# Reordering the tensor-engine products of the slab pair that runs behind a norm: held-back low-part products for one norm and a lagged middle product for another

A Trainium2 kernel in raw Bass, reviewed for correctness before it was run.

## The reference

~~~python
import jax, jax.numpy as jnp
from jax import lax
import numpy as np
D_MODEL = 1024
BATCH = 1
SEQ = 512
DEPTH = 2
GRID_W = 64
CTX_LEN = 256
MIX_WIDTH = D_MODEL
RET_WIDTH = MIX_WIDTH // 2
RET_HEADS = 8
RET_HEAD_DIM = RET_WIDTH // RET_HEADS
FOURIER_WIDTH = MIX_WIDTH // 4
FOURIER_GROUPS = 4
CONV_WIDTH = MIX_WIDTH // 4
CONV_GROUPS = 4
CHUNK = 128
ROPE_BASE = 10000.0
FFN_HIDDEN = ((8 * D_MODEL // 3 + 127) // 128) * 128
EPS = 1e-6
Q0 = 0
K0 = Q0 + RET_WIDTH
V0 = K0 + RET_WIDTH
G0 = V0 + RET_WIDTH
F0 = G0 + RET_WIDTH
CB0 = F0 + FOURIER_WIDTH
CC0 = CB0 + CONV_WIDTH
CH0 = CC0 + CONV_WIDTH
IN_WIDTH = CH0 + CONV_WIDTH
kernel_name = 'hybrid_retention_fourier_shortconv_dit'
def rmsnorm(x, g=None):
    xf = x.astype(jnp.float32)
    y = xf * lax.rsqrt(jnp.mean(xf * xf, axis=-1, keepdims=True) + EPS)
    if g is not None:
        y = y * g.astype(jnp.float32)
    return y.astype(x.dtype)
def dwconv3(x, w):
    xp = jnp.pad(x, ((0, 0), (1, 1), (0, 0)))
    return xp[:, :-2] * w[0] + xp[:, 1:-1] * w[1] + xp[:, 2:] * w[2]
def axial_rope(T):
    rows = T // GRID_W
    row = jnp.repeat(jnp.arange(rows, dtype=jnp.float32), GRID_W)
    col = jnp.tile(jnp.arange(GRID_W, dtype=jnp.float32), rows)
    n_freq = RET_HEAD_DIM // 4
    freq = ROPE_BASE ** (-jnp.arange(n_freq, dtype=jnp.float32) / n_freq)
    ang = jnp.concatenate([row[:, None] * freq, col[:, None] * freq], axis=-1)
    return jnp.cos(ang)[None, :, None, :], jnp.sin(ang)[None, :, None, :]
def apply_rope(t, cos, sin):
    half = t.shape[-1] // 2
    t1, t2 = t[..., :half], t[..., half:]
    return jnp.concatenate([t1 * cos - t2 * sin, t1 * sin + t2 * cos], axis=-1)
def _to_chunks(t):
    B, T, H, d = t.shape
    return t.reshape(B, T // CHUNK, CHUNK, H, d)
def _state_decay(log_decay):
    i = jnp.arange(CHUNK, dtype=jnp.float32)
    zeta = jnp.exp(log_decay[:, None] * (CHUNK - 1.0 - i))
    return zeta, jnp.exp(log_decay * CHUNK)
def _chunk_states(kc, vc, log_decay, init):
    zeta, chunk_decay = _state_decay(log_decay)
    u = jnp.einsum('bnjhd,hj,bnjhe->nbhde', kc, zeta, vc)
    def step(state, u_n):
        return chunk_decay[None, :, None, None] * state + u_n, state
    final, prev = lax.scan(step, init, u)
    return prev, final
def retention_scan(q, k, v, log_decay, init):
    B, T, H, d = q.shape
    i = jnp.arange(CHUNK, dtype=jnp.float32)
    diff = i[:, None] - i[None, :]
    intra = jnp.where(diff >= 0, jnp.exp(log_decay[:, None, None] * jnp.maximum(diff, 0.0)), 0.0)
    xi = jnp.exp(log_decay[:, None] * (i + 1.0))
    qc, kc, vc = _to_chunks(q), _to_chunks(k), _to_chunks(v)
    scores = jnp.einsum('bnihd,bnjhd->bnhij', qc, kc) * intra
    o_intra = jnp.einsum('bnhij,bnjhe->bnihe', scores, vc)
    prev, final = _chunk_states(kc, vc, log_decay, init)
    o_cross = jnp.einsum('bnihd,hi,nbhde->bnihe', qc, xi, prev)
    return (o_intra + o_cross).reshape(B, T, H, d), final
def fourier_mix(f):
    B, T, Cf = f.shape
    fg = f.astype(jnp.float32).reshape(B, T, FOURIER_GROUPS, Cf // FOURIER_GROUPS)
    out = jnp.fft.fft2(fg, axes=(1, 3), norm='ortho').real
    return out.reshape(B, T, Cf).astype(f.dtype)
def _heads(a, B, T):
    return a.astype(jnp.float32).reshape(B, T, RET_HEADS, RET_HEAD_DIM)
def token_mixers(p, log_decay_f, log_decay_b, init_f, init_b, conv_w, rope):
    B, T, _ = p.shape
    q = _heads(p[..., Q0:K0], B, T)
    k = _heads(p[..., K0:V0], B, T) * RET_HEAD_DIM ** -0.5
    v = _heads(p[..., V0:G0], B, T)
    if rope is not None:
        cos, sin = rope
        q = apply_rope(q, cos, sin)
        k = apply_rope(k, cos, sin)
    o_f, s_f = retention_scan(q, k, v, log_decay_f, init_f)
    o_b, s_b = retention_scan(q[:, ::-1], k[:, ::-1], v[:, ::-1], log_decay_b, init_b)
    o = o_f + o_b[:, ::-1]
    o = o * lax.rsqrt(jnp.mean(o * o, axis=-1, keepdims=True) + EPS)
    ret = o.reshape(B, T, RET_WIDTH).astype(p.dtype) * jax.nn.silu(p[..., G0:F0])
    four = fourier_mix(p[..., F0:CB0])
    conv = p[..., CB0:CC0] * dwconv3(p[..., CC0:CH0] * p[..., CH0:IN_WIDTH], conv_w)
    return jnp.concatenate([ret, four, conv], axis=-1), s_f, s_b
def conv_ffn(h, w_up, w_conv, w_down):
    u = dwconv3(h @ w_up, w_conv)
    val, gate = jnp.split(u, 2, axis=-1)
    return (val * jax.nn.silu(gate)) @ w_down
def setup_inputs(seed: int = 0) -> dict:
    key = jax.random.key(seed)
    ks = jax.random.split(key, 14)
    f32 = jnp.float32
    def nrm(k, shape, scale):
        return jax.random.normal(k, shape, f32) * scale
    base = np.log(2.0 ** (5.0 + np.arange(RET_HEADS)) - 1.0).astype(np.float32)
    return {
        'x': nrm(ks[0], (BATCH, SEQ, D_MODEL), 1.0),
        'c': nrm(ks[1], (BATCH, D_MODEL), 1.0),
        'ctx': nrm(ks[2], (BATCH, CTX_LEN, D_MODEL), 1.0),
        'c_ctx': nrm(ks[3], (D_MODEL,), 1.0),
        'w_mod': nrm(ks[4], (DEPTH, D_MODEL, 6 * D_MODEL), D_MODEL ** -0.5),
        'b_mod': nrm(ks[5], (DEPTH, 6 * D_MODEL), 0.02),
        'w_in': nrm(ks[6], (DEPTH, D_MODEL, IN_WIDTH), D_MODEL ** -0.5),
        'ret_decay_logit': jnp.asarray(base) + nrm(ks[7], (DEPTH, 2, RET_HEADS), 0.1),
        'mix_conv_w': nrm(ks[8], (DEPTH, 3, CONV_WIDTH), 3 ** -0.5),
        'w_out': nrm(ks[9], (DEPTH, MIX_WIDTH, D_MODEL), MIX_WIDTH ** -0.5),
        'ffn_w_up': nrm(ks[10], (DEPTH, D_MODEL, 2 * FFN_HIDDEN), D_MODEL ** -0.5),
        'ffn_conv_w': nrm(ks[11], (DEPTH, 3, 2 * FFN_HIDDEN), 3 ** -0.5),
        'ffn_w_down': nrm(ks[12], (DEPTH, FFN_HIDDEN, D_MODEL), FFN_HIDDEN ** -0.5),
        'final_norm_g': 1.0 + nrm(ks[13], (D_MODEL,), 0.05),
    }
def reference(x, c, ctx, c_ctx, w_mod, b_mod, w_in, ret_decay_logit, mix_conv_w, w_out,
              ffn_w_up, ffn_conv_w, ffn_w_down, final_norm_g):
    B, T, _ = x.shape
    Bc, Lc, _ = ctx.shape
    rope = axial_rope(T)
    zero_state = jnp.zeros((Bc, RET_HEADS, RET_HEAD_DIM, RET_HEAD_DIM), jnp.float32)
    silu_c = jax.nn.silu(c)
    silu_cc = jax.nn.silu(c_ctx)
    for l in range(DEPTH):
        last = l == DEPTH - 1
        sh1, sc1, g1, sh2, sc2, g2 = jnp.split((silu_c @ w_mod[l] + b_mod[l])[:, None, :], 6, axis=-1)
        csh1, csc1, cg1, csh2, csc2, cg2 = jnp.split(silu_cc @ w_mod[l] + b_mod[l], 6)
        log_decay = jax.nn.log_sigmoid(ret_decay_logit[l].astype(jnp.float32))
        hc = rmsnorm(ctx) * (1 + csc1) + csh1
        if last:
            kv = hc @ w_in[l][:, K0:G0]
            kc = _heads(kv[..., :RET_WIDTH], Bc, Lc) * RET_HEAD_DIM ** -0.5
            vc = _heads(kv[..., RET_WIDTH:], Bc, Lc)
            st_f = _chunk_states(_to_chunks(kc), _to_chunks(vc), log_decay[0], zero_state)[1]
            st_b = _chunk_states(_to_chunks(kc[:, ::-1]), _to_chunks(vc[:, ::-1]), log_decay[1], zero_state)[1]
        else:
            y_c, st_f, st_b = token_mixers(hc @ w_in[l], log_decay[0], log_decay[1],
                                           zero_state, zero_state, mix_conv_w[l], None)
        hx = rmsnorm(x) * (1 + sc1) + sh1
        y_x, _, _ = token_mixers(hx @ w_in[l], log_decay[0], log_decay[1],
                                 st_f, st_b, mix_conv_w[l], rope)
        x = x + g1 * (y_x @ w_out[l])
        x = x + g2 * conv_ffn(rmsnorm(x) * (1 + sc2) + sh2, ffn_w_up[l], ffn_conv_w[l], ffn_w_down[l])
        if not last:
            ctx = ctx + cg1 * (y_c @ w_out[l])
            ctx = ctx + cg2 * conv_ffn(rmsnorm(ctx) * (1 + csc2) + csh2, ffn_w_up[l], ffn_conv_w[l], ffn_w_down[l])
    return rmsnorm(x, final_norm_g)
_drawn_inputs = setup_inputs
def setup_inputs(seed=0):
    import zlib
    import numpy as np
    out = dict(_drawn_inputs(seed))
    spreads = {}
    factors = {}
    for name, (base, spread) in spreads.items():
        noise = np.random.default_rng([zlib.crc32(name.encode()), seed]).standard_normal(out[name].shape)
        drawn = base * np.exp(spread * noise) if base else spread * noise
        out[name] = __import__('jax').numpy.asarray(drawn.astype(out[name].dtype))
    for name, factor in factors.items():
        out[name] = (out[name] * factor).astype(out[name].dtype)
    return out
~~~

## The kernel before

This version passed the check below.

Parts that the change does not touch are left out, as marked.

~~~python
import concourse.bass as bass
from concourse import mybir
from concourse.alu_op_type import AluOpType as ALU
import numpy as np
P = 128
T, C = 512, 256
TC = T + C
D = 1024
KB = D // P
DEPTH = 2
H, HD = 8, 64
HB = H * HD // P
CH = 128
NLC, NCC = T // CH, C // CH
FB = 256 // P
FG = 64
HID = 2816
NHB = HID // P
GROUPS = [8, 7, 7]
HALF = TC // 2
BANK = 512
EPS = 1e-6
GRID_W = 64
ROPE_BASE = 10000.0
SH1, SC1, G1, SH2, SC2, G2 = range(6)
START_SLOTS = 6
CG = 32
def start_place(b):
    return b if b < START_SLOTS else b - START_SLOTS + 2
Y_ORDER = [6, 7, 0, 1, 2, 3, 4, 5]
NLF = NLC // 2
def dft_slabs(layer):
    return NLF + (NCC if layer == 0 else 0)
def stream_plan():
    at, plan = 0, {}
    for l in range(DEPTH):
        for name, n in (("kvq", 3 * HB), ("cch", 2 * FB), ("cbf", 2 * FB), ("g", HB),
                        ("dft", dft_slabs(l)), ("out", KB)):
            plan[l, name] = at
            at += n
        for g, n in enumerate(GROUPS):
            plan[l, "up", g] = at
            at += 2 * n
            plan[l, "down", g] = at
            at += KB
    plan["end"] = at
    return plan
PLAN = stream_plan()
K_SLABS, V_SLABS, Q_SLABS = [0, 1, 2, 4], [3, 5, 7, 9], [6, 8, 10, 11]
def k_slab(l, j):
    return PLAN[l, "kvq"] + K_SLABS[j]
def v_slab(l, j):
    return PLAN[l, "kvq"] + V_SLABS[j]
def q_slab(l, j):
    return PLAN[l, "kvq"] + Q_SLABS[j]
def slab_blocks(s):
    for l in range(DEPTH):
        for g, n in enumerate(GROUPS):
            if PLAN[l, "down", g] <= s < PLAN[l, "down", g] + KB:
                return n
    return KB
def narrow(s):
    return PLAN[0, "dft"] + NLF <= s < PLAN[0, "dft"] + NLF + NCC
def split_ready(s, half):
    if type(s) is int and s == 0:
        return 2 + 4 * half
    if type(s) is int and s == 1:
        return 4 + 4 * half
    return 4 * s + 2 + 2 * half
def pair_uses(s):
    return (s - sum(dft_slabs(l) for l in range(DEPTH) if PLAN[l, "dft"] < s)) // 2
MOD_ORDER = ([(0, k, b) for k in (SC1, SH1, G1, SH2, SC2, G2) for b in range(KB)]
             + [(1, k, b) for k in (SC1, SH1, G1, SH2, SC2, G2) for b in range(KB)])
MOD_START = 2 * KB
NORMS = ["n2_0", "n1_1", "n2_1", "final"]
def group_tokens(a, b):
    return (b - a) // (P // CG)
def norm_parts(name):
    return [(0, 0, T), (1, T, TC)] if name in NORMS[:2] else [(0, 0, C), (0, C, T)]
POOL_LOWS = ([5, 6, 7], [1, 3, 5])
POOL_LOWS_ALL = sum(len(ks) for ks in POOL_LOWS)
HIGH_LAG, LOW_LAG = 1, 6
SUMS_BEHIND, ROOTS_BEHIND = (0, 2), (0, 5)
SECOND_LAG = 3
NT = 5
SUMS_AT, ROOTS_AT = 5, 3
def pool_lows_before(name, part, k):
    return POOL_LOWS_ALL * NORMS.index(name) + part * len(POOL_LOWS[0]) + len([j for j in POOL_LOWS[part] if j < k])
def low_ready(norms, pool_low, name, part, k):
    if k in POOL_LOWS[part]:
        return pool_low, pool_lows_before(name, part, k) + 1
    first = part * (KB - len(POOL_LOWS[0]))
    return norms[name]["h_ready"], first + len([j for j in range(k + 1) if j not in POOL_LOWS[part]])
MODS_UNIT = [2, 2, 2, 2, 4, 4, 0, 0]
MODS_SLAB = {2: 2, 6: 2, 7: 2, 9: 2, 10: 2, 11: 2, 12: 2, 13: 2}
MODS_KVQ = sum(MODS_UNIT)
MODS_FIRST_OUT = [2, 2, 2, 2]
MODS_LAST = 2
MODS_AT = {PLAN[0, "up", g] + 2 * i + 1: 1 for g in (0, 1) for i in range(GROUPS[g])}
MODS_AT.update({PLAN[0, "up", 2] + 2 * i + 1: 1 for i in range(0, GROUPS[2], 2)})
MODS_AT.update({PLAN[0, "down", g] + j: n for g, pair in ((0, (2, 1)), (1, (2, 1)), (2, (2, 1)))
                for j in range(KB - 2 * (g == 2)) for n in (pair[j % 2],)})
EARLY_LOWS = KB - FB
HIGH_BEHIND = {0: [(0, 0)], 2: [(0, 1)], 3: [(1, 0), (1, 1)]}
def out_front(s):
    for l in range(DEPTH):
        if PLAN[l, "out"] <= s < PLAN[l, "out"] + 2:
            return True
    return False
def front_highs(s, half):
    l = int(s >= PLAN[1, "kvq"])
    return 4 * l + 2 * (s - PLAN[l, "out"]) + half + 1
VALUES_EARLY = 2
KEYS_EARLY = 4
MIXER_LEAD = KB
MIXER_TAIL = 4
STATE_SHARE = 2
MOD_KIND = [SC1, SH1, G1, SH2, SC2, G2]
def mod_col(l, kind, b=0):
    return (l * 6 + MOD_KIND.index(kind)) * KB + b
def mod_streams(col):
    return 1 if col >= mod_col(DEPTH - 1, G1) else 2
def retention_plan(l):
    c0, c1 = NLC, NLC + 1
    items = [("state", (c0, None, 4), (c1, None, 4)), ("state", (c1, 4, 0), (c0, 4, 3))]
    if l == 0:
        items += [("chunk", c0, T, slice(HD, P), 4), ("chunk", c1, T + CH, slice(0, HD), 4)]
    pairs = [("state", (c, c, c + 1), (NLC - 1 - c, NLC - 1 - c, NLC - 2 - c)) for c in range(NLC - 1)]
    chunk = [("chunk", c, c * CH, slice(0, P), c) for c in range(NLC)]
    return items + [pairs[0], pairs[1], chunk[1], pairs[2], chunk[2], chunk[0], chunk[3]]
def states_ready(n):
    return 2 * n - 1 if n else 0
def state_bank(n):
    return 2 if n == 2 else 3
def state_first(plan, i):
    return next((item[0] for item in plan[i + 1:] if item[0] in ("state", "roots")), None) == "state"
def query_directions(rows):
    return [d for d in range(2) if rows.start <= HD * d < rows.stop]
def mixer_plan(l):
    order = retention_plan(l)
    chunks = [item for item in order if item[0] == "chunk"]
    states = [item for item in order if item[0] == "state"]
    steps = [states[:2]]
    states = states[2:]
    if l:
        steps.append([states.pop(0)])
    for n, item in enumerate(chunks):
        if n == 0:
            steps.append([("scores",) + item[1:]] + ([states.pop(0)] if l else []))
        steps.append([("out",) + item[1:]] + ([states.pop(0)] if states else []))
        steps.append(([("scores",) + chunks[n + 1][1:]] if n + 1 < len(chunks) else []) + [("sums",) + item[1:]])
        steps.append([("roots",) + item[1:]])
    tiles = [("tile", phase, j, k) for phase, n in (("cch", 2 * FB), ("cbf", 2 * FB), ("g", HB))
             for j in range(n) for k in range(KB)]
    plan, used = tiles[:MIXER_LEAD], MIXER_LEAD
    spread, shares = len(tiles) - MIXER_LEAD - MIXER_TAIL, [STATE_SHARE if s[0][0] == "state" else 1 for s in steps]
    for n, step in enumerate(steps):
        upto = MIXER_LEAD + spread * sum(shares[:n + 1]) // sum(shares)
        plan += tiles[used:upto] + step
        used = upto
    half = MIXER_TAIL // 2
    return plan + tiles[used:used + half] + [("channels", 0), ("channels", 1)] + tiles[used + half:]
def build_program(nc, io):
    fp32, f32r = mybir.dt.float32, mybir.dt.float32r
    ACT = mybir.ActivationFunctionType
    top = [(nc.sbuf_base + 63) // 64 * 64]
    def at(name, shape, offset, dt=fp32):
        return nc.alloc_sbuf_tensor_at(name, shape, dt, offset=offset)
    def new(name, shape, dt=fp32):
        t = at(name, shape, top[0], dt)
        top[0] += (int(np.prod(shape[1:])) * 4 + 31) // 32 * 32
        return t
    x = new("x", [P, KB, TC])
    h_hi = new("h_hi", [P, KB, TC], f32r)
    h_lo = new("h_lo", [P, KB, TC], f32r)
    raw = [new(f"raw{i}", [P, 8 * P]) for i in range(2)]
    w_hi = [new(f"w_hi{i}", [P, 8 * P], f32r) for i in range(2)]
    w_lo = [new(f"w_lo{i}", [P, 8 * P], f32r) for i in range(2)]
    mask = new("mask", [P, 2, 4, CH])
    xi = new("xi", [P, 2, HB, CH])
# ... lines 181 to 188 left out
    root_probe = new("root_probe", [P, 1])
    n_mod = len(MOD_ORDER)
    modv = new("modv", [P, 2, n_mod])
    vec_w = {"bmod": n_mod, "ffnw": DEPTH * 2 * NHB * 3, "mixw": DEPTH * FB * 3, "fng": KB, "logit": DEPTH * 24}
# ... lines 193 to 207 left out
    Y = at("Y", [P, KB, TC], work)
# ... lines 209 to 240 left out
    pair_all = nc.alloc_psum_tensor("pair", [P, 2048], fp32)
    pair = [pair_all[:, 0:1024], pair_all[:, 1024:2048]]
    aux_all = nc.alloc_psum_tensor("aux", [P, 2048], fp32)
# ... lines 244 to 259 left out
    V_ORDER = [0, 1, 4, 5, 2, 3]
# ... lines 261 to 301 left out
    S = []
# ... lines 303 to 326 left out
    with block:
        @block.sync
        def _(sp):
# ... lines 330 to 366 left out
            for s in range(2, 3 * HB + 2):
                sp.wait_ge(split, split_ready(s - 2, 1))
                load_slab(s, s % 2)
                if s == 2:
                    for i, name in enumerate(("c", "c_ctx")):
                        sp.dma_start(c_b[:, i, :], io[name].to_broadcast([P, D])).then_inc(c_loaded, 16)
                load_mods(m, MODS_SLAB.get(s, 0))
                m += MODS_SLAB.get(s, 0)
            assert m == MODS_KVQ
            s = 3 * HB + 2
# ... lines 377 to 394 left out
            for s in range(PLAN[0, "up", 0] + 2, PLAN[1, "kvq"] + 2):
                sp.wait_ge(split, 4 * (s - 1))
                load_slab(s, s % 2)
                load_mods(m, MODS_AT.get(s - 2, 0))
                m += MODS_AT.get(s - 2, 0)
            def swap(src, slab, unit):
                p = unit % 2
# ... lines 402 to 431 left out
        def _(pool):
# ... lines 433 to 455 left out
            def lows(name):
                for part, (_, a, b) in enumerate(norm_parts(name)):
                    for k in POOL_LOWS[part]:
                        n = KB * part + k
                        pool.wait_ge(shifted, pool_lows_before(name, part, k) + 1)
                        nc.gpsimd.tensor_tensor(h_lo[:, k, a:b], nt_ring[n % NT][:, a:b], h_hi[:, k, a:b].bitcast(fp32),
                                                ALU.subtract).then_inc(pool_low, 1)
            behind = {PLAN[0, "up", 0] + 2: "n2_0", PLAN[1, "kvq"] + 2: "n1_1", PLAN[1, "up", 0] + 2: "n2_1"}
            for s in range(PLAN["end"]):
                if s in behind:
# ... lines 466 to 474 left out
        def _(act):
# ... lines 476 to 508 left out
            def norm(name, ncol, l, sh, x_ready):
# ... lines 510 to 524 left out
                for k in range(KB):
                    for st, a, b in cols:
                        act.wait_ge(s["nt_ready"], len(cols) * k + st + 1)
                        nc.scalar.activation(h_hi[:, k, a:b], nt[k % 2][:, a:b], ACT.Identity,
                                             bias=mod(l, st, sh, k)).then_inc(s["hi_ready"], 1)
# ... lines 530 to 536 left out
            def norm_in_parts(name, first, sh, x_ready):
                s, l, at_ = norms[name], 0 if name == "n2_0" else 1, 2 * NORMS.index(name)
                (_, _, mid), (_, _, ncol) = parts = norm_parts(name)
                def square(k, a, b):
# ... lines 541 to 586 left out
            def x_after(first_slab, ctx):
                def ready(k):
                    act.wait_ge(*drained_by(first_slab + k))
                    if ctx is not None:
                        act.wait_ge(ctx[0], ctx[1] + k + 1)
                return ready
            for l in range(DEPTH):
                s = S[l]
# ... lines 595 to 713 left out
                for k in Y_ORDER[dft_slabs(l) - 2:]:
                    output_hi(k)
                    for p, half in HIGH_BEHIND.get(k, ()):
                        high_weights(PLAN[l, "out"] + p, half)
                if l == 0:
# ... lines 719 to 754 left out
        def _(dve):
# ... lines 756 to 771 left out
            def ring_mods(m, n, scratch=aux01):
                for j in range(m, m + n):
                    dve.wait_ge(mod_loaded[j % 2], 16 * (j // 2 + 1))
                    mod_dots(j, mod_slot[j % 2][:, :], scratch)
            def one_plus(l, kind, ready):
                c, n = mod_col(l, kind), mod_streams(mod_col(l, kind))
                nc.vector.tensor_scalar(modv[:, 0:n, c:c + KB], modv[:, 0:n, c:c + KB], 1.0, None, ALU.add).then_inc(ready, 1)
            dve.wait_ge(fills, 2)
            def log_decays():
# ... lines 781 to 814 left out
            def norm(name, ncol, l, sc, sh):
# ... lines 816 to 831 left out
                def first_mods(b):
                    dve.wait_ge(start_turned, b + 1)
                    for kind, one in ((0, 1.0), (1, 0.0)):
                        i = kind * KB + b
                        nc.vector.scalar_tensor_tensor(
                            modv[:, :, i:i + 1], aux(1)[:, 4 * b + 2 * kind:4 * b + 2 * kind + 2].unsqueeze(2), one,
                            vecs[:, vec_at["bmod"] + i:vec_at["bmod"] + i + 1].unsqueeze(1).to_broadcast([P, 2, 1]),
                            ALU.add, ALU.add).then_inc(start_ready, 1)
# ... lines 840 to 848 left out
                def low(k):
                    for st, a, b in cols:
                        dve.wait_ge(s["hi_ready"], len(cols) * k + st + 1)
                        nc.vector.scalar_tensor_tensor(h_lo[:, k, a:b], nt[k % 2][:, a:b], mod(l, st, sh, k),
                                                       h_hi[:, k, a:b].bitcast(fp32), ALU.add, ALU.subtract)\
                            .then_inc(s["h_ready"], 1)
                for k in range(KB):
                    if k > 1:
                        dve.wait_ge(s["h_ready"], len(cols) * (k - 1))
                    scale(k)
                    low(k)
            def norm_in_parts(name, first, kind, sc, sh, mods=None, mods_in=None):
                s, at_ = norms[name], 2 * NORMS.index(name)
                lx = 0 if name in ("n2_0", "n1_1") else 1
                l = 0 if name == "n2_0" else 1
                parts = norm_parts(name)
                ncol = parts[1][2]
# ... lines 866 to 951 left out
            for l in range(DEPTH):
# ... lines 953 to 1042 left out
                for at_, item in enumerate(plan):
# ... lines 1044 to 1061 left out
                    if item[0] == "state":
                        n_state += 1
                        dve.wait_ge(s["u_done"], n_state)
                        U = aux(state_bank(n_state)).rearrange("p (h e) -> p h e", h=H)
# ... lines 1066 to 1073 left out
                        if state_first(plan, at_):
                            prepare(n_state)
                        elif n_state < len(pairs):
                            put_off.append(n_state)
                        if n_state == 1:
# ... lines 1079 to 1084 left out
                    if name == "out":
                        if conv_due:
                            convolution(conv_due.pop(0))
                        if n_chunk + 1 < len(chunks):
                            dve.wait_ge(s["o_done"], n_chunk + 1)
                            decayed_queries(n_chunk + 1)
# ... lines 1091 to 1177 left out
                if l == 0:
                    dve.wait_ge(c_ready, 3)
                residual(PLAN[l, "out"], G1, s.get("x1_ctx"), 0, m, [n // 2 for n in MODS_FIRST_OUT for _ in range(2)]
                         if l == 0 else None, f"n2_{l}")
                def second_scales():
# ... lines 1183 to 1189 left out
                for g, n in enumerate(GROUPS):
                    s0 = PLAN[l, "up", g]
                    def hidden_block(i, base, by_stream):
                        def outer_taps(t, p, w):
# ... lines 1194 to 1198 left out
                            for k, (dst, src, tap) in enumerate(ops):
                                ins = nc.vector.scalar_tensor_tensor(dst, src, vec_dyn("ffnw", w + tap), dst,
                                                                     ALU.mult, ALU.add)
                                if k < len(ops) - 1:
                                    chain(ins, base)
                                else:
# ... lines 1205 to 1208 left out
                        if l == 0:
                            before = sum(MODS_AT.get(s0 + 2 * j + 1, 0) for j in range(i))
                            ring_mods(m + before, MODS_AT.get(s0 + 2 * i + 1, 0))
                        dve.wait_ge(s["tg_ready"], u + 1 + i)
                        outer_taps(tg, 1, w + 3 * NHB)
# ... lines 1214 to 1221 left out
                    if l == 0:
                        for i in range(n):
                            hidden_block(i, None, g == 0 and i == 0)
                        m += sum(MODS_AT.get(s0 + j, 0) for j in range(2 * n))
                    else:
                        start, per = steps[0], 2
# ... lines 1228 to 1231 left out
                    u += n
                    counts = [MODS_AT.get(PLAN[l, "down", g] + j, 0) for j in range(KB)] if l == 0 else None
                    residual(PLAN[l, "down", g], G2, s.get("x2_ctx"), g * KB if l == 0 else 0, m, counts,
                             None if g < len(GROUPS) - 1 else "final" if l else "n1_1")
                    if l == 0:
                        m += sum(counts)
# ... lines 1238 to 1247 left out
        def _(pe):
# ... lines 1249 to 1258 left out
            def begin(p, s, uses):
                pe.wait_ge(split, split_ready(s, 0))
                if uses is not None:
                    pe.wait_ge(drained[p], uses)
            def tile(p, s, n, order, hi, lo, cols, ready):
                k = order[n]
                if n == 4:
                    pe.wait_ge(split, split_ready(s, 1))
                hi_ready, lo_ready = ready(n) if ready is not None else (None, None)
                if hi_ready is not None:
                    pe.wait_ge(*hi_ready)
                t = slice(n * P, n * P + P)
                ins = products(pair[p], cols, (w_hi[p][:, t], w_lo[p][:, t]), hi[:, k, :], lo[:, k, :],
                               n == 0, n == len(order) - 1, lo_ready)
                if n == 3:
                    ins.then_inc(half_done[p], 1)
                if n == len(order) - 1:
                    ins.then_inc(done, 1)
            def slab(p, s, uses, order, *rest):
                begin(p, s, uses)
                for n in range(len(order)):
                    tile(p, s, n, order, *rest)
            def in_turns(n, lag):
                return [(p, k - lag * p) for k in range(n + lag) for p in range(2) if 0 <= k - lag * p < n]
            def last_late(n, others):
                return ([(0, k) for k in range(n - 1)] + [(1, k) for k in range(others)] + [(0, n - 1)]
                        + [(1, k) for k in range(others, n)])
            def high_weights_first(s, order, hi, lo, cols, ready):
                pe.wait_ge(front_high, front_highs(s, 0))
                pe.wait_ge(drained[0], pair_uses(s))
                for kind, blocks in ((0, range(4)), (2, range(2)), (1, range(4)), (2, range(2, 4))):
                    if kind == 1:
                        pe.wait_ge(split, 4 * s + 2)
                    for n in blocks:
                        if kind != 1:
                            pe.wait_ge(*ready(n)[kind // 2])
                        wt, xt = ((w_hi, hi), (w_lo, hi), (w_hi, lo))[kind]
                        for a, b in cols:
# ... lines 1297 to 1299 left out
                ins.then_inc(half_done[0], 1)
            def first_pair(first, order, hi, lo, cols, ready, turns, high_first=False):
                uses = pair_uses(first) or None
                if high_first:
                    high_weights_first(first, order, hi, lo, cols, ready)
                for p, k in turns:
                    if high_first and p == 0 and k < 4:
                        continue
                    if k == 0:
                        begin(p, first + p, uses)
                    tile(p, first + p, k, order, hi, lo, cols, ready)
            def start_mods(b):
                pe.wait_ge(start_loaded[b], 16)
# ... lines 1313 to 1331 left out
                uses = pair_uses(first)
                with pe.Fori(0, n) as i:
                    for p in range(2):
                        slab(p, 2 * i + (first + p), i + uses, *rest)
            def sum_squares(name, k):
                s, at_ = norms[name], 0
                pe.wait_ge(s["odd_sq_ready"] if k % 2 else s["sq_ready"], k // 2 + 1)
                for st, a, b in layer_cols(0):
                    w = group_tokens(a, b)
                    for g in range(P // CG):
                        ins = nc.tensor.matmul(aux(2)[g * CG:g * CG + CG, at_:at_ + w], ones[:, 0:1].to_broadcast([P, CG]),
                                               sq_ring[k % 4][:, a + g * w:a + g * w + w], start=k == 0 and st == 0,
                                               stop=k == KB - 1, skip_group_check=True)
                    at_ += w
                ins.then_inc(s["sq_summed"] if k < KB - 1 else s["sums_done"], 1)
            def part_tile(p, s, n, order, hi, lo, name, part, ready, halves_=(0, 1, 2)):
                k = order[n]
                _, a, b = norm_parts(name)[part]
                opens = n == 0 and (part == 0 or a == T)
                if part == 0 and n == 4 and 0 in halves_:
                    pe.wait_ge(split, 4 * s + 4)
                hi_ready, lo_ready = ready(part, n) if ready is not None else (None, None)
                if hi_ready is not None and 0 in halves_:
                    pe.wait_ge(*hi_ready)
                w = slice(n * P, n * P + P)
                for j in halves_:
                    wt, xt = ((w_hi, hi), (w_lo, hi), (w_hi, lo))[j]
                    if j == 2 and lo_ready is not None:
                        pe.wait_ge(*lo_ready)
                    ins = nc.tensor.matmul(pair[p][:, a:b], wt[p][:, w], xt[:, k, a:b], start=opens and j == 0,
                                           stop=n == len(order) - 1 and j == 2, skip_group_check=True)
                if part == 1 and 2 in halves_:
                    if n == 3:
                        ins.then_inc(half_done[p], 1)
                    elif n == len(order) - 1:
                        ins.then_inc(done, 1)
                return ins
            def part_sums(name, part):
                s = norms[name]
                _, a, b = norm_parts(name)[part]
                for i, (buf, wait) in enumerate(((sq_sum, (s["sq_added"], KB - 2 + part)),
                                                 (sq[1], (s["sq_ready"], KB + 2 * part)))):
                    pe.wait_ge(*wait)
                    w = group_tokens(a, b)
                    for g in range(P // CG):
                        ins = nc.tensor.matmul(part_sum(part, slice(g * CG, g * CG + CG), w),
                                               ones[:, 0:1].to_broadcast([P, CG]),
                                               buf[:, a + g * w:a + g * w + w], start=i == 0, stop=i == 1)
                ins.then_inc(s["sums_done"], 1)
            def spread(out, rows, w):
                for g in range(P // CG):
                    ins = nc.tensor.matmul(out[:, g * w:g * w + w], small[:, 8 + g:9 + g].to_broadcast([P, P]),
                                           rows, start=True, stop=True)
                return ins
            def spread_by_rows(banks, rows, w):
                for g in range(P // CG):
                    r = slice(g * CG, g * CG + CG)
                    ins = nc.tensor.matmul(banks[:, g, 0:w], small[r, 6:7].to_broadcast([CG, P]), rows[r], start=True, stop=True)
                return ins
            def part_roots(name, part):
                s = norms[name]
                _, a, b = norm_parts(name)[part]
                pe.wait_ge(s["rinv_ready"], 2 * NORMS.index(name) + part + 1)
                w = group_tokens(a, b)
                spread_by_rows(spread_banks(name, part), roots[:, part, 0:w], w).then_inc(s["rbc_ready"], 1)
            def slabs_into_norm(first, order, hi, lo, cols, ready, name, free, turns=None):
                rest = (order, hi, lo, cols, ready)
                first_pair(first, *rest, turns or last_late(len(order), 5 if name in NORMS[:2] else 4), turns is not None)
                slabs(first + 2, KB // 2 - 2, *rest)
                s0, at_ = first + KB - 2, 2 * NORMS.index(name)
                one = (order, hi, lo, name)
                for p in range(2):
                    begin(p, s0 + p, pair_uses(s0))
                    for n in range(len(order)):
                        ins = part_tile(p, s0 + p, n, *one, 0, None)
                    ins.then_inc(part_done, 1)
                for p in range(2):
                    pe.wait_ge(part_added, at_ + p + 1)
                    for n in range(len(order)):
                        if p == 0 and n == SUMS_AT:
                            for w in free:
                                pe.wait_ge(*w)
                            part_sums(name, 0)
                        if p and n == ROOTS_AT:
                            part_roots(name, 0)
                        part_tile(p, s0 + p, n, *one, 1, None)
                if name == "final":
                    part_sums(name, 1)
                    part_roots(name, 1)
            def pair_behind_norm(first, name):
                s, uses = norms[name], pair_uses(first)
                one = (all_k, h_hi, h_lo, name)
                def ready(part, n):
                    return (s["hi_ready"], KB * part + n + 1), low_ready(norms, pool_low, name, part, n)
                turns = in_turns(KB, HIGH_LAG)
                for n in range(len(turns) + LOW_LAG):
                    if n < len(turns):
                        p, k = turns[n]
                        if k == 0:
                            begin(p, first + p, uses)
                        part_tile(p, first + p, k, *one, 0, ready, (0, 1))
                        if turns[n] == SUMS_BEHIND:
                            part_sums(name, 1)
                        if turns[n] == ROOTS_BEHIND:
                            part_roots(name, 1)
                    if n >= LOW_LAG:
                        p, k = turns[n - LOW_LAG]
                        part_tile(p, first + p, k, *one, 0, ready, (2,))
                for p in range(2):
                    lag = 0 if p else SECOND_LAG
                    for n in range(KB + lag):
                        if n < KB:
                            part_tile(p, first + p, n, *one, 1, ready, (0, 1))
                        if n >= lag:
                            part_tile(p, first + p, n - lag, *one, 1, ready, (2,))
            def spread_roots(name, part):
                s, at_ = norms[name], group_tokens(0, T) * part
                w = group_tokens(*layer_cols(0)[part][1:])
                pe.wait_ge(s["rinv_ready"], part + 1)
                spread(aux(2 + part), both_roots[:, at_:at_ + w], w).then_inc(s["rbc_ready"], 1)
            pe.wait_ge(fills, 2)
            all_k = list(range(KB))
            for l in range(DEPTH):
                s = S[l]
                both, lat = [(0, HALF), (HALF, TC)], [(0, T)]
                cols = both if l == 0 else lat
                n1, n2 = norms[f"n1_{l}"], norms[f"n2_{l}"]
                if l == 0:
                    pe.wait_ge(x_loaded[0], 16)
                    keep_busy(3)
                    for k in range(KB):
                        sum_squares("n1_0", k)
                        if k in (3, 5):
                            keep_busy(k // 2)
                    pe.wait_ge(c_ready, 1)
                    start_mods(0)
                    pe.wait_ge(first_loaded, 16 * 2)
                    spread_roots("n1_0", 0)
                    turn_mods(0)
                    spread_roots("n1_0", 1)
                    start_mods(1)
                def parts_ready(hi_sem, lo_sem, per):
                    return lambda n: ((hi_sem, per * (n + 1)), (lo_sem, per * (n + 1)))
                k0 = PLAN[l, "kvq"]
                kv_rest = (all_k, h_hi, h_lo, both, parts_ready(n1["hi_ready"], n1["h_ready"], 2))
                if l == 0:
                    begin(0, 0, None)
                    for k in range(KB):
                        tile(0, 0, k, *kv_rest)
                        if k < 2:
                            turn_mods(k + 1)
                        if 0 < k < KB - 2:
                            start_mods(k + 2)
                        if k == 0:
                            begin(1, 1, None)
                        tile(1, 1, k, *kv_rest)
                        if k == 0:
                            start_mods(2)
                        elif k + 2 < KB:
                            turn_mods(k + 2)
                else:
                    pair_behind_norm(k0, "n1_1")
                def values(j):
                    slab_ = v_slab(l, j)
                    pe.wait_ge(split, 4 * slab_ + 2)
                    if j == 0:
                        pe.wait_ge(*drained_by(k_slab(l, 1)))
                        pe.wait_ge(n1["nt_ready"], 2 * KB)
                    for half in range(2):
                        if half:
                            pe.wait_ge(split, 4 * slab_ + 4)
                        k, w = 2 * j + half, slice(half * 4 * P, (half + 1) * 4 * P)
                        for c in range(NLC + NCC):
                            t = slice(c * P, c * P + P)
                            for n, (xt, wt) in enumerate(((h_hi, w_hi), (h_hi, w_lo), (h_lo, w_hi))):
                                ins = nc.tensor.matmul(v_bank(c), xt[:, k, t], wt[1][:, w], start=k == 0 and n == 0,
                                                       stop=k == KB - 1 and n == 2)
                        ins.then_inc(done if half else half_done[1], 1)
                def turn_keys(c):
                    if c < 4:
                        pe.wait_ge(s["v_moved"], c + 2)
                    else:
                        pe.wait_ge(s["k_moved"], c - 3)
                    for b in range(HB):
                        ins = nc.tensor.transpose(key_bank(c)[:, b * P:b * P + P], kT[:, b, c * CH:c * CH + CH], ident[:, :])
                    ins.then_inc(s["tr_done"], 1)
                for n in range(2, 3 * HB):
                    if n in V_SLABS:
                        values(V_SLABS.index(n))
                        continue
                    p, sl = n % 2, k0 + n
                    uses = both if n in K_SLABS else cols
                    begin(p, sl, pair_uses(sl - p))
                    if n == Q_SLABS[2]:
                        pe.wait_ge(s["roped"], HB)
                    for k in range(KB):
                        tile(p, sl, k, all_k, h_hi, h_lo, uses, None)
                        if n == Q_SLABS[2] and k >= KB - KEYS_EARLY:
                            turn_keys(k - (KB - KEYS_EARLY))
                        elif n == Q_SLABS[3] and k < NLC + NCC - KEYS_EARLY:
                            turn_keys(KEYS_EARLY + k)
                n_state = n_chunk = n_queries = n_scores = 0
                def channels(n):
                    if n >= 2:
                        pe.wait_ge(s["G_split"], n - 1)
                    bank = aux(n % 2)
# ... lines 1538 to 1554 left out
                for item in mixer_plan(l):
# ... lines 1556 to 1599 left out
                    elif name == "out":
                        n_queries += 2 * len(query_directions(rows))
                        pe.wait_ge(s["qxi_ready"], n_queries)
                        pe.wait_ge(s["state_ready"], states_ready(n_state))
# ... lines 1604 to 1668 left out
                if l == 0:
                    pe.wait_ge(s["mid_ready"], 1)
                turns = [(p, k) for a, b in ((0, KB - 2), (KB - 2, KB)) for p in range(2) for k in range(a, b)]
                slabs_into_norm(PLAN[l, "out"], Y_ORDER, h_hi, h_lo, cols, parts_ready(s["y_hi"], s["y_split"], 1),
                                f"n2_{l}", [(s["four_ready"], FB * len(cols))], turns)
                u = 0
                for g, n in enumerate(GROUPS):
# ... lines 1676 to 1679 left out
                    rest = (list(range(n)), hid_hi, hid_lo, cols,
                            lambda k: ((s["hid_hi_ready"], u + k + 1), (s["hid_ready"], u + k + 1)))
                    if g < len(GROUPS) - 1:
                        first_pair(down, *rest, last_late(n, 5 if l == 0 else 4))
                        slabs(down + 2, KB // 2 - 1, *rest)
# ... lines 1685 to 1687 left out
def tables():
# ... lines 1689 to 1694 left out
    row, colm = np.repeat(np.arange(rows), GRID_W), np.tile(np.arange(GRID_W), rows)
    ang = np.concatenate([row[:, None] * freq, colm[:, None] * freq], axis=-1).T
    parts.append(np.tile(np.cos(ang), (4, 1)))
    parts.append(np.tile(np.concatenate([-np.sin(ang), np.sin(ang)]), (2, 1)))
    scale = HD ** -0.5
    parts += [np.maximum(diff, 0), (diff >= 0) * scale, np.maximum(-diff, 0), (diff <= 0) * scale]
    parts += [np.tile(i + 1, (P, 1)), np.tile(CH - i, (P, 1))]
# ... lines 1702 to 1727 left out
def kernel(x, c, ctx, c_ctx, w_mod, b_mod, w_in, ret_decay_logit, mix_conv_w, w_out, ffn_w_up, ffn_conv_w,
# ... lines 1729 to 1780 left out
    io = {k[3:]: nc.dram_tensor(k, v.shape, mybir.dt.from_np(v.dtype), kind="ExternalInput").ap()
          for k, v in arrays.items()}
    io["out"] = nc.dram_tensor("out", (KB, P, T), mybir.dt.float32, kind="ExternalOutput").ap()
# ... lines 1784 to 1788 left out
~~~

## The change

The pair of weight slabs that starts behind a norm consumes activations as ScalarE, VectorE and GpSimd produce them, so TensorE can stall on the late low parts or on the weights' low parts. For `n2_0` the last four low products of the first token part are held back and issued after the first slab's second part, which fills the wait with work that is already ready. For `n2_1` the product with the weights' low part runs one turn behind the product with the high part. Every product is still accumulated exactly once.

~~~diff
--- before.py
+++ after.py
@@ -81,8 +81,10 @@
 POOL_LOWS_ALL = sum(len(ks) for ks in POOL_LOWS)
 HIGH_LAG, LOW_LAG = 1, 6
 SUMS_BEHIND, ROOTS_BEHIND = (0, 2), (0, 5)
 SECOND_LAG = 3
+HELD_LOWS = {"n2_0": 4}
+MIDDLE_LAG = {"n2_1": 1}
 NT = 5
 SUMS_AT, ROOTS_AT = 5, 3
 def pool_lows_before(name, part, k):
     return POOL_LOWS_ALL * NORMS.index(name) + part * len(POOL_LOWS[0]) + len([j for j in POOL_LOWS[part] if j < k])
@@ -1423,14 +1425,19 @@
                 one = (all_k, h_hi, h_lo, name)
                 def ready(part, n):
                     return (s["hi_ready"], KB * part + n + 1), low_ready(norms, pool_low, name, part, n)
                 turns = in_turns(KB, HIGH_LAG)
-                for n in range(len(turns) + LOW_LAG):
+                middle_lag, held = MIDDLE_LAG.get(name, 0), HELD_LOWS.get(name, 0)
+                for n in range(len(turns) + LOW_LAG - held):
                     if n < len(turns):
                         p, k = turns[n]
                         if k == 0:
                             begin(p, first + p, uses)
-                        part_tile(p, first + p, k, *one, 0, ready, (0, 1))
+                        part_tile(p, first + p, k, *one, 0, ready, (0,) if middle_lag else (0, 1))
+                    if middle_lag and middle_lag <= n < len(turns) + middle_lag:
+                        p, k = turns[n - middle_lag]
+                        part_tile(p, first + p, k, *one, 0, ready, (1,))
+                    if n < len(turns):
                         if turns[n] == SUMS_BEHIND:
                             part_sums(name, 1)
                         if turns[n] == ROOTS_BEHIND:
                             part_roots(name, 1)
@@ -1438,8 +1445,11 @@
                         p, k = turns[n - LOW_LAG]
                         part_tile(p, first + p, k, *one, 0, ready, (2,))
                 for p in range(2):
                     lag = 0 if p else SECOND_LAG
+                    if p:
+                        for q, k in turns[len(turns) - held:]:
+                            part_tile(q, first + q, k, *one, 0, ready, (2,))
                     for n in range(KB + lag):
                         if n < KB:
                             part_tile(p, first + p, n, *one, 1, ready, (0, 1))
                         if n >= lag:
~~~

## The check

The check is the build for the chip, then a run in the instruction-level simulator with its race detector on. The run must end, and the outputs must be finite and agree with the reference within bounds. The ways it can end:

A. it passes
B. a data race: two accesses to the same memory (SBUF, PSUM or DRAM) that nothing orders, a PSUM bank conflict among them
C. a semaphore race: a wait that different increments can meet, or an increment or clear that is not ordered with a wait and can change what the wait sees
D. deadlock or hang: instructions wait on each other for ever, whether the build finds the cycle, the simulator stops, or the run times out
E. NaN or inf turns up in an output or on the way
F. wrong values: finite, but they differ from the reference by more than the check allows
G. a read of memory that was never written or still holds another tile's data, or an access out of bounds
H. the build refuses the kernel: no space, an operand or instruction that the hardware rules do not allow, or a check of the builder such as low-precision accumulation
I. the chip stops the program with an error

## The review, before the run

The change touches only `pair_behind_norm`, so the risk lies in which products now run after a release that other engines wait on.

**Turn list.** `in_turns(8, 1)` gives 16 turns: (0,0), (0,1), (1,0), (0,2), (1,1), and so on. Index 11 is (0,6), 12 is (1,5), 13 is (0,7), 14 is (1,6) and 15 is (1,7). With `held = 4` the first loop runs 16 + 6 − 4 = 18 steps, so lows are issued for turns 0 to 11. `turns[len(turns) - held:]` covers 12 to 15. Each low product is therefore issued once, none dropped and none doubled.

**Release of slab 0 (least trusted).** The four held turns are not all of slab 1; turn 13 is (0,7). They are issued under `if p:`, after the whole `p == 0` trip of the second-part loop. That trip ends with `part_tile(0, first, 7, ..., 1, ready, (2,))`. There `if part == 1 and 2 in halves_` reaches `ins.then_inc(done, 1)`, which announces slab `first` as complete.

The held (0,7) product is issued after that increment. It writes `pair[0][:, 0:512]` and reads `w_hi[0]` block 7, since `j == 2` selects `(w_hi, lo)`. No later increment that a reader of slab `first` would naturally wait on covers it.

Two kinds of consumer act on `done`:
- The drain of slab `first` reads `pair[0]`, including the first-part bank, while TensorE may still be accumulating there. It is a write against a read of one PSUM bank and quadrant with no order between them. The skill page "PSUM — Partial Sum Buffer" says such a pair is a collision and that the hardware does not arbitrate it.
- The weight split of slab `first + 2` reuses `w_hi[0]`. `half_done[0]` frees blocks 0 to 3 and `done` frees blocks 4 to 7. The raw slab is fetched early (`sp.wait_ge(split, 4 * (s - 1))`), so that split can overwrite block 7 while the held product still has to read it.

The split and drain code is left out, but the two-step release matches `split_ready` and the `n == 3` / last-block increments. Before the change every part 0 low preceded all of part 1, so `done` covered it. If the drain wins, the missing low term also leaves a small value error, but the unordered access comes first.

**Held products of slab 1.** (1,5), (1,6) and (1,7) precede every part 1 product of slab 1, so that slab's `half_done[1]` and `done` still cover them. Safe.

**Accumulation flags.** For `n2_0`, part 0 is columns 0:512 (bank 0 of the pair) and part 1 is 512:768 (bank 1). Opening part 1 with `a == T` does not clear part 0's bits while its lows are pending. Safe.

**Waits of the held lows.** `low_ready` asks `pool_low` or `h_ready` for part 0 counts, and GpSimd issues its part 0 lows before its part 1 lows. No new cycle appears.

**Middle lag for `n2_1`.** Highs run with `(0,)`, middles with `(1,)` one step later, lows with `(2,)` six steps later. The bound `n < len(turns) + middle_lag` reaches turn 15 inside the 22 steps. The high product has already taken `hi_ready` and, at `n == 4`, `split` ≥ 4s + 4, which covers `w_lo`. `start` belongs to `j == 0` and `stop` to `j == 2`, so the flags stay right. All part 0 products precede part 1 and its releases. Safe.

**Sums and roots.** They are still keyed by `turns[n]`, guarded by `n < len(turns)`, and are not disturbed by reassigning `p, k`. Safe.

**`n1_1`.** Both lookups give 0. The slice `turns[16:]` is empty, so its order is unchanged.

Shapes, dtypes and space are unchanged.

Chances: A 5%, B 85%, C 1%, D 1%, E 1%, F 5%, G 1%, H 1%, I 0%.

Forecast: B

## The result

The version failed with a data race.

~~~text
PsumBankConflict: PSUM bank conflict (core 0): Activation READ(pair) and the earlier PE WRITE(pair) both use PSUM bank 0, partitions 0-31, and nothing orders them: the earlier instruction is PE instruction #2098 and engine Activation is only synchronized with PE instructions through #2096. Two engines may not access one 2048-byte PSUM bank within the same 32-partition quadrant at the same time, reads included and whether or not their bytes overlap (here partitions 0-127 on PE and 0-127 on Activation): the bank is one single-ported RAM per partition and the hardware does not arbitrate. On trn2 the NEFF runs to completion and NRT reports TRAINIUM_NC_ERROR_TYPE_PSUM_COLLISION (NRT_EXEC_COMPLETED_WITH_ERR, code 1004), a colliding read can return corrupted data and a colliding Activation or DVE write is mostly dropped; measured for every pairing of a PE write, an Activation read or write and a DVE read or write in one block, clean across quadrants and across banks. Order the two with a semaphore wait, or put them on different banks. (neuron-cc's scheduler fences such pairs, in a pass concourse does not run; Tile serializes the accesses to each PSUM bank.)
Prior Instruction I-8391 :  PE Matmult wait:S[h_low_by_gpsimd]>=3 out=[dt.float32@pair_set:[[2048, 128], [1, 512]]] in=[dt.float32r@h_lo_51_set+5376:[[6144, 128], [1, 512]], dt.float32r@w_hi0_54_set+896:[[1024, 128], [1, 128]]] start_tensor_calc=False stop_tensor_calc=True tile_size=(128, 128) tile_position=(0, 0) 
Current Instruction I-2892 : ACT Activation wait:S[slab_done]>=37 out=[dt.float32@tv_104_set:[[768, 128], [1, 768]]] in=[dt.float32@pair_set:[[2048, 128], [1, 768]], 0, dt.float32@vecs_68_set+97:[[428, 128], [1, 1]], 0] func=ActivationFunctionType.Copy  update:S[tv_ready_0]++1
~~~

## The repair

A later version passed the same check. Against the failing version:

~~~diff
--- before.py
+++ after.py
@@ -1420,40 +1420,40 @@
                 if name == "final":
                     part_sums(name, 1)
                     part_roots(name, 1)
             def pair_behind_norm(first, name):
                 s, uses = norms[name], pair_uses(first)
                 one = (all_k, h_hi, h_lo, name)
                 def ready(part, n):
                     return (s["hi_ready"], KB * part + n + 1), low_ready(norms, pool_low, name, part, n)
                 turns = in_turns(KB, HIGH_LAG)
-                middle_lag, held = MIDDLE_LAG.get(name, 0), HELD_LOWS.get(name, 0)
-                for n in range(len(turns) + LOW_LAG - held):
+                middle_lag, held = MIDDLE_LAG.get(name, 0), [(1, k) for k in range(KB - HELD_LOWS.get(name, 0), KB)]
+                for n in range(len(turns) + LOW_LAG):
                     if n < len(turns):
                         p, k = turns[n]
                         if k == 0:
                             begin(p, first + p, uses)
                         part_tile(p, first + p, k, *one, 0, ready, (0,) if middle_lag else (0, 1))
                     if middle_lag and middle_lag <= n < len(turns) + middle_lag:
                         p, k = turns[n - middle_lag]
                         part_tile(p, first + p, k, *one, 0, ready, (1,))
                     if n < len(turns):
                         if turns[n] == SUMS_BEHIND:
                             part_sums(name, 1)
                         if turns[n] == ROOTS_BEHIND:
                             part_roots(name, 1)
-                    if n >= LOW_LAG:
+                    if n >= LOW_LAG and turns[n - LOW_LAG] not in held:
                         p, k = turns[n - LOW_LAG]
                         part_tile(p, first + p, k, *one, 0, ready, (2,))
                 for p in range(2):
                     lag = 0 if p else SECOND_LAG
                     if p:
-                        for q, k in turns[len(turns) - held:]:
+                        for q, k in held:
                             part_tile(q, first + q, k, *one, 0, ready, (2,))
                     for n in range(KB + lag):
                         if n < KB:
                             part_tile(p, first + p, n, *one, 1, ready, (0, 1))
                         if n >= lag:
                             part_tile(p, first + p, n - lag, *one, 1, ready, (2,))
             def spread_roots(name, part):
                 s, at_ = norms[name], group_tokens(0, T) * part
                 w = group_tokens(*layer_cols(0)[part][1:])
~~~

## Which parts matter

Each of these was run through the same check:

- the repair without its part at lines 1444 to 1444 (from `if n >= LOW_LAG:`) of the failing version: passed the check

## Why

**The cause.** With `HELD_LOWS = {"n2_0": 4}` the failing version holds back `turns[len(turns) - held:]`, the last four of 16 turns. `in_turns(KB, HIGH_LAG)` interleaves the two slabs, and its indices 12 to 15 are (1,5), (0,7), (1,6) and (1,7). One held turn, (0,7), belongs to slab 0.

The shortened loop `range(len(turns) + LOW_LAG - held)` has 18 steps, so its lows stop at turn 11. The low product of (0,7) is issued only under `if p:`, after the whole `p == 0` trip. That trip's last low reaches `if part == 1 and 2 in halves_` with `n == len(order) - 1` and executes `ins.then_inc(done, 1)`. Slab 0 is therefore announced complete before its last product is issued.

**The message.** The prior instruction reads `h_lo` at 5376 = 7 × 768 and `w_hi0` at 896 = 7 × 128, so it is block 7 of slab 0. It writes 512 columns of `pair`, which is part 0. Its wait `h_low_by_gpsimd` >= 3 is what `low_ready` gives for `k = 7`: `pool_lows_before` is 2, plus 1.

The current instruction waits for `slab_done` >= 37 and copies all 768 columns of that pair. `PLAN[0, "up", 0]` is 12 + 4 + 4 + 4 + 4 + 8 = 36, so 37 fits one increment per slab through the first up slab. ScalarE is ordered through PE #2096 and the conflict is with #2098. That fits the `done` product followed by (1,5) and then (0,7).

Before the change, every part 0 low came before part 1, so `done` covered it.

**The repair.** Two parts put the products back on the right side of the release:
- `held` becomes `[(1, k) for k in range(KB - HELD_LOWS.get(name, 0), KB)]`. For `n2_0` this is (1,4) to (1,7), all slab 1. They run before slab 1's part 1 products, hence before its `half_done[1]` and `done`.
- The first loop runs all `len(turns) + LOW_LAG` = 22 steps, so (0,7), turn 13, gets its low at step 19, before part 1.

`for q, k in held:` only adapts to the list. This cures the fault: no product of slab 0 follows its release any more.

**The line that does not matter to the race.** The repair without `turns[n - LOW_LAG] not in held` passed. In that variant the full first loop issues the lows of (1,4) to (1,7), and the second loop issues them again. They are counted twice, which is wrong arithmetic, yet still within the check's bounds. So the line has no part in removing the conflict. It keeps each product single, and this check does not notice its absence.

The repair leaves `MIDDLE_LAG` and the `(0,)` / `(1,)` split for `n2_1` as they were, and they are not the cause.

**Not settled.** The held (0,7) product also reads `w_hi[0]` block 7 after `done`. Whether the split of a later slab could overwrite it depends on lines left out, and the run stopped at the bank conflict first. The loop range and the `held` list were not tried apart.

## On a chip

Yes, it could do harm. The skill page "PSUM — Partial Sum Buffer" reports that a TensorE write overlapping a ScalarE read in one bank and quadrant raises `PSUM_COLLISION` (status 1004) and can give the reader wrong data. By the code, a drain that reads first would also miss the last low product; whether the two overlap in a given run is a matter of timing.

## The review in hindsight

The review was right, in both letter and place. The deciding step was writing out the turn list and seeing that "The four held turns are not all of slab 1; turn 13 is (0,7)". It then followed slab 0's `done` to the end of the `p == 0` trip, before the held loop. The instruction in the tool's message is that product: block 7, columns 0 to 511, with the `pool_low` wait of 3.

It chose the drain of `pair[0]` as a consumer, which is what ScalarE was doing. Its second consumer, the weight split overwriting `w_hi[0]`, was neither confirmed nor refuted by the run. Its remark that a lost low term leaves only a small error fits the later run in which four doubled low products still passed. No real flaw is seen.

## What to carry to other kernels

When products are moved later in an accumulation, list by number which slab or bank each moved one belongs to, and find the increment that releases that bank. Every write must come before its release, so a slice of an interleaved turn list taken by position has to be checked for turns of the other slab. Also count that each product is issued exactly once: the run with four low products doubled passed, so a value check may not show it.
